# A change to a kernel

A Trainium2 kernel in Tile. Each change is traced through the code before it is run; then its result is given, and at the end why.

## The inputs

From the reference program:

~~~python
D_MODEL = 1024
BATCH = 1
SEQ = 256
DEPTH = 2
GRID_W = 64
CTX_LEN = 256
N_MOD = 9
D_FF = 2816
CONV_CH = D_MODEL
CONV_K = 31
DN_DK = 128
DN_DV = 128
DN_HEADS = D_MODEL // 128
DN_HK = DN_HEADS * DN_DK
DN_HV = DN_HEADS * DN_DV
SHORT_K = 3
CHUNK = 64
EPS = 1e-6
O_CONV = 0
O_QKV = O_CONV + 2 * CONV_CH
O_Z = O_QKV + 2 * DN_HK + DN_HV
O_AB = O_Z + DN_HV
O_GATE = O_AB + 4 * DN_HEADS
N_IN = O_GATE + 2 * D_MODEL
kernel_name = "hybrid_conformer_gdn_prefix_dit"
_drawn_inputs = setup_inputs
def setup_inputs(seed: int = 0) -> dict:
    key = jax.random.key(seed)
    ks = jax.random.split(key, 32)
    def nrm(k, shape, scale=1.0):
        return scale * jax.random.normal(k, shape, jnp.float32)
    dt = jnp.exp(jax.random.uniform(ks[20], (DEPTH, 2, DN_HEADS), jnp.float32, math.log(1e-3), math.log(1e-1)))
    return {
        "x": nrm(ks[0], (BATCH, SEQ, D_MODEL)),
        "c": nrm(ks[1], (BATCH, D_MODEL)),
        "ctx": nrm(ks[2], (BATCH, CTX_LEN, D_MODEL)),
        "c_ctx": nrm(ks[3], (D_MODEL,)),
        "ada_w": nrm(ks[4], (DEPTH, D_MODEL, N_MOD * D_MODEL), 0.5 * D_MODEL ** -0.5),
        "ada_b": nrm(ks[5], (DEPTH, N_MOD * D_MODEL), 0.02),
        "ffn1_norm": 1.0 + nrm(ks[6], (DEPTH, D_MODEL), 0.1),
        "ffn1_w13": nrm(ks[7], (DEPTH, D_MODEL, 2 * D_FF), D_MODEL ** -0.5),
        "ffn1_w2": nrm(ks[8], (DEPTH, D_FF, D_MODEL), D_FF ** -0.5),
        "mix_norm": 1.0 + nrm(ks[9], (DEPTH, D_MODEL), 0.1),
        "w_in": nrm(ks[10], (DEPTH, D_MODEL, N_IN), D_MODEL ** -0.5),
        "conv_dw": nrm(ks[11], (DEPTH, CONV_K, CONV_CH), CONV_K ** -0.5),
        "conv_dw_b": nrm(ks[12], (DEPTH, CONV_CH), 0.02),
        "conv_ln_g": 1.0 + nrm(ks[13], (DEPTH, CONV_CH), 0.1),
        "conv_ln_b": nrm(ks[14], (DEPTH, CONV_CH), 0.02),
        "conv_proj": nrm(ks[15], (DEPTH, CONV_CH, D_MODEL), CONV_CH ** -0.5),
        "dn_short": nrm(ks[16], (DEPTH, SHORT_K, 2 * DN_HK + DN_HV), SHORT_K ** -0.5),
        "dn_a_log": jnp.log(jax.random.uniform(ks[17], (DEPTH, 2, DN_HEADS), jnp.float32, 1.0, 16.0)),
        "dn_dt_bias": dt + jnp.log(-jnp.expm1(-dt)),
        "dn_onorm": 1.0 + nrm(ks[18], (DEPTH, DN_DV), 0.1),
        "dn_proj": nrm(ks[19], (DEPTH, DN_HV, D_MODEL), DN_HV ** -0.5),
        "w_out": nrm(ks[21], (DEPTH, D_MODEL, D_MODEL), D_MODEL ** -0.5),
        "ffn2_norm": 1.0 + nrm(ks[22], (DEPTH, D_MODEL), 0.1),
        "ffn2_w13": nrm(ks[23], (DEPTH, D_MODEL, 2 * D_FF), D_MODEL ** -0.5),
        "ffn2_w2": nrm(ks[24], (DEPTH, D_FF, D_MODEL), D_FF ** -0.5),
        "final_norm": 1.0 + nrm(ks[25], (D_MODEL,), 0.1),
    }
def setup_inputs(seed=0):
    import zlib
    import numpy as np
    out = dict(_drawn_inputs(seed))
    spreads = {}
    factors = {'ctx': 3.493,
     'c_ctx': 5.927,
     'conv_dw_b': 8.0,
     'conv_ln_g': 3.167,
     'conv_ln_b': 8.0,
     'dn_onorm': 3.675,
     'ffn2_norm': 2.708}
    for name, (base, spread) in spreads.items():
        noise = np.random.default_rng([zlib.crc32(name.encode()), seed]).standard_normal(out[name].shape)
        drawn = base * np.exp(spread * noise) if base else spread * noise
        out[name] = __import__('jax').numpy.asarray(drawn.astype(out[name].dtype))
    for name, factor in factors.items():
        out[name] = (out[name] * factor).astype(out[name].dtype)
    return out
~~~

## The kernel

This version passes the check below. Parts that the changes do not touch are left out, as marked.

~~~python
from contextlib import ExitStack
from itertools import chain
from types import SimpleNamespace
import numpy as np
import concourse.bacc as _bacc
import concourse.bass as bass
from concourse import bass_utils, mybir
from concourse.masks import make_identity, make_lower_triangular, make_upper_triangular
from concourse.tile import TileContext
F32 = mybir.dt.float32
F32R = mybir.dt.float32r
AF = mybir.ActivationFunctionType
ALU = mybir.AluOpType
PSUM = bass.MemoryType.PSUM
DRAM = bass.MemoryType.DRAM
D, KT, DFF, FT, H = 1024, 8, 2816, 22, 8
T = 512
EPS = 1e-6
FULL = slice(0, T)
STREAM = (slice(0, 256), slice(256, 512))
PLAN = ((0, 2, 3, 4, 4, 5, 6, 7, 9, 11, 15, 15, 16, 16), (13, 14, 15, 16, 17, 18, 24, 24, 24, 24, 24, 24, 24, 24))
MERGE = ((19, 1), (28, 2))
CP = (1000, 0)
def blk(b):
    return slice(32 * b, 32 * b + 32)
class Rows(list):
    def __getitem__(self, i):
        return list.__getitem__(self, i[1])[i[0], i[2]] if isinstance(i, tuple) else list.__getitem__(self, i)
class Net:
    def __init__(self, ctx, tc, a, out):
        self.tc, self.nc, self.a, self.out = tc, tc.nc, a, out
        nc = tc.nc
        pool = lambda name, bufs, **kw: ctx.enter_context(tc.tile_pool(name=name, bufs=bufs, **kw))
# ... lines 34 to 36 left out
        self.rawp = pool("rawp", 3)
# ... lines 38 to 45 left out
        cst = lambda name, n=128: self.cp.tile([128, n], F32, name=name)
        self.ident = cst("ident")
        make_identity(nc, self.ident)
        self.ones = cst("ones")
        nc.vector.memset(self.ones, 1.0)
        self.mhalf = cst("mhalf", 16)
        nc.vector.memset(self.mhalf, -0.5)
# ... lines 53 to 61 left out
    def left(self, name, bufs=1):
        return self.tc.tile_pool(name=name, bufs=bufs, side="left", reuse_waits="tile")
    def right(self, name, bufs=1):
        return self.tc.tile_pool(name=name, bufs=bufs, side="right", reuse_waits="tile")
    def psm(self):
        return self.pm.tile([128, 512], F32, tag="pm", name="pm")
    def psx(self):
        return self.px.tile([128, 512], F32, tag="px", name="px")
    def w512(self, name):
        return self.wk.tile([128, 512], F32, tag="w512", name=name, bufs=4)
    def background(self):
        self.credit += self.rate
        while self.bg and self.credit >= 1:
            self.credit -= 1
            self.bg.pop(0)()
    def beside(self, jobs, calls):
        self.bg, self.rate, self.credit = jobs, len(jobs) / calls, 0.0
    def split(self, hi, lo, x):
        nc = self.nc
        nc.scalar.activation(out=hi, in_=x, func=AF.Copy)
        nc.vector.tensor_tensor(out=lo, in0=x, in1=hi.bitcast(F32), op=ALU.subtract)
    def weights(self, src, nk, pool=None):
        nc = self.nc
        raw = self.rawp.tile([128, 8, 128], F32, tag="raw", name="raw")
        nc.sync.dma_start(out=raw[:, :nk, :], in_=src.rearrange("(k p) m -> p k m", p=128))
        kw = dict(bufs=4) if pool else {}
        hi, lo = ((pool or self.wp).tile([128, 8, 128], F32R, tag=t, name=t, **kw) for t in ("whi", "wlo"))
        with self.tc.high_priority():
            self.split(hi[:, :nk, :], lo[:, :nk, :], raw[:, :nk, :])
        self.background()
        return hi, lo
    def column(self, src, col):
        nk, k0, out = src.shape[0] // 128, 0, []
        for g in ([8] if nk == 8 else [8, 7, 7]):
            out.append((self.weights(src[k0 * 128:(k0 + g) * 128, col:col + 128], g), k0, g))
            k0 += g
        return out
    def mm3(self, ps, w, x, tok, n=None):
        nc = self.nc
        n = n or w[-1][1] + w[-1][2]
        for (wh, wl), k0, g in w:
            for j in range(g):
                k = k0 + j
                for p, (u, v) in enumerate(((wh, x[0]), (wh, x[1]), (wl, x[0]))):
                    nc.tensor.matmul(ps, lhsT=u[:, j, :], rhs=v[:, k, tok], start=k == 0 and p == 0, stop=k == n - 1 and p == 2)
    def project(self, src, col, x, tok):
        ps = self.psm()
        w = self.column(src, col)
        self.mm3(ps[:, tok], w, x, tok)
        return ps
    def project_halves(self, specs, x, after=None):
        ps = [self.psm() for _ in specs]
        ws = [self.column(src, col) for src, col in specs]
        for s, st in enumerate(STREAM):
            for p, w in zip(ps, ws):
                self.mm3(p[:, st], w, x, st)
            if after:
                after(s, ps)
        return ps
    def rows_to_cols(self, pieces, name, bufs=None):
        nc = self.nc
        tot = sum(p.shape[0] // 128 for p in pieces)
        rows = self.w512("rows")[:, :128]
        r = 0
        for p in pieces:
            m = p.shape[0] // 128
            self.small.dma_start(out=rows[r:r + m, :], in_=p.rearrange("(r c) -> r c", c=128))
            r += m
        ps = self.psx()
        nc.tensor.transpose(ps[:, :tot], rows[:tot, :], self.ident[:tot, :tot])
        cols = self.vp.tile([128, tot], F32, tag=name, name=name, **({} if bufs is None else dict(bufs=bufs))) if bufs != 0 else self.w512(name)[:, :tot]
        nc.vector.tensor_copy(out=cols, in_=ps[:, :tot])
        return cols
    def start(self, pool):
        nc, a = self.nc, self.a
        self.h = self.hp.tile([128, KT, T], F32, tag="h", name="h")
        xs, ss = [], self.sp.tile([128, 4], F32, tag="ss", name="ss", bufs=1)
        for t in range(4):
            src = (a["ctx"], a["x"])[t // 2][0]
            x = pool.tile([128, 1024], F32, tag="tok", name="xtok")
            nc.scalar.dma_start(out=x, in_=src[(t % 2) * 128:(t % 2) * 128 + 128, :])
            xs.append(x)
        self.decay, self.dtb = (self.cp.tile([128, 2, 2, 8], F32, name=n) for n in ("decay", "dtb"))
        flat = lambda t: t.rearrange("p l d h -> p (l d h)")
        for t, src in ((self.decay, "dn_a_log"), (self.dtb, "dn_dt_bias")):
            nc.sync.dma_start(out=flat(t), in_=a[src].rearrange("l d h -> (l d h)").partition_broadcast(128))
        nc.scalar.activation(out=flat(self.decay), in_=flat(self.decay), func=AF.Exp)
        nc.vector.tensor_scalar(out=flat(self.decay), in0=flat(self.decay), scalar1=-1.0, scalar2=None, op0=ALU.mult)
        g = self.rows_to_cols([a["c_ctx"], a["c"][0], a["final_norm"]], "gcols", 1)
        self.final = g[:, 16:24]
        self.sc = self.cp.tile([128, 8, 32], F32, name="sc")
        nc.vector.memset(self.sc, 0.0)
        nc.scalar.activation(out=self.sc[:, :, 0:2].rearrange("p k s -> p s k"),
                             in_=g[:, 0:16].rearrange("p (s k) -> p s k", s=2), func=AF.Silu)
        for t, x in enumerate(xs):
            junk = pool.tile([128, 1024], F32, tag="junk", name="junk", bufs=1)
            nc.scalar.activation(out=junk, in_=x, func=AF.Square, accum_out=ss[:, t:t + 1])
            for q in range(2):
                ps = self.psx()
                for j in range(4):
                    k = q * 4 + j
                    nc.tensor.transpose(ps[:, j * 128:(j + 1) * 128], x[:, k * 128:(k + 1) * 128], self.ident)
                nc.vector.tensor_copy(out=self.h[:, q * 4:q * 4 + 4, t * 128:(t + 1) * 128],
                                      in_=ps.rearrange("p (j t) -> p j t", j=4))
        return self.token_pow(ss, D)
    def layer(self, l):
        nc, a, vp = self.nc, self.a, self.vp
        y = SimpleNamespace(l=l)
        v = self.rows_to_cols([a[n][l] for n in ("ffn1_norm", "mix_norm", "ffn2_norm", "conv_dw_b", "conv_ln_g",
                                                 "conv_ln_b", "dn_onorm", "ada_b")], "v1")
        y.gn = [v[:, 0:8], v[:, 8:16], v[:, 16:24]]
        y.dwb, y.lng, y.lnb, y.onorm, y.adab = v[:, 24:32], v[:, 32:40], v[:, 40:48], v[:, 48:49], v[:, 49:121]
        y.mods = vp.tile([128, 9, 8, 2], F32, tag="mods", name="mods")
        y.nA = vp.tile([128, 3, 8, 2], F32, tag="nA", name="nA")
        y.gate = vp.tile([128, 3, 8, 2], F32, tag="gate", name="gate")
        return y
    def mixer_vectors(self, y):
        nc, a, vp = self.nc, self.a, self.vp
        y.dns = self.rows_to_cols([a["dn_short"][y.l].rearrange("t c -> (t c)")], "dns", 1)
        dw = a["conv_dw"][y.l]
        y.cdw = vp.tile([128, 31, 8], F32, tag="cdw", name="cdw", bufs=1)
        for t0, nt in ((0, 16), (16, 15)):
            c = self.rows_to_cols([dw[t0:t0 + nt].rearrange("t c -> (t c)")], "cdwp", 0)
            nc.vector.tensor_scalar(out=y.cdw[:, t0:t0 + nt, :].rearrange("p t k -> p (t k)"), in0=c, scalar1=0.5,
                                    scalar2=None, op0=ALU.mult)
    def modulation(self, y, mods, ps, k0, n, src):
        nc = self.nc
        sb = self.w512("adas")[:, :n]
        nc.scalar.activation(out=sb, in_=ps[:, :n], func=AF.Copy)
        pt = self.psx()
        for j in range(n // 128):
            nc.tensor.transpose(pt[:, j * 128:(j + 1) * 128], sb[:, j * 128:(j + 1) * 128], self.ident)
        v = src(pt[:, :n])
        g, nj = v.shape[1], v.shape[2]
        for i in range(g):
            m, r = (mods[0], i) if len(mods) == 1 else (mods[i], 0)
            ks = slice(k0 + r * nj, k0 + (r + 1) * nj)
            b = y.adab[:, m * 8 + ks.start:m * 8 + ks.stop]
            nc.vector.tensor_tensor(out=y.mods[:, m, ks], in0=v[:, i], in1=b.unsqueeze(2).to_broadcast([128, nj, 2]), op=ALU.add)
        for m in mods:
            q, r = divmod(m, 3)
            n = nj if len(mods) > 1 else g * nj
            ks = slice(k0, k0 + n)
            if r == 1:
                nc.vector.scalar_tensor_tensor(out=y.nA[:, q, ks], in0=y.mods[:, m, ks], scalar=1.0,
                                               in1=y.gn[q][:, ks].unsqueeze(2).to_broadcast([128, n, 2]), op0=ALU.add, op1=ALU.mult)
            if r == 2:
                nc.vector.tensor_scalar(out=y.gate[:, q, ks], in0=y.mods[:, m, ks], scalar1=0.5, scalar2=None, op0=ALU.mult)
    def ada_now(self, y, part, pool):
        nc = self.nc
        w = self.a["ada_w"][y.l]
        ps = self.psx()
        for k in (0, 4):
            for m in range(2):
                c0 = m * 1024 + part * 256
                wt = pool.tile([128, 4, 256], F32, tag="adaw", name="adaw", bufs=10)
                nc.sync.dma_start(out=wt, in_=w[k * 128:(k + 4) * 128, c0:c0 + 256].rearrange("(k p) c -> p k c", p=128))
                for i in range(4):
                    for j in range(2):
                        g = 2 * m + j
                        nc.tensor.matmul(ps[32 * g:32 * g + 32, :128], lhsT=self.sc[:, k + i, :], rhs=wt[:, i, j * 128:(j + 1) * 128],
                                         start=k + i == 0, stop=k + i == 7, tile_position=(0, 32 * g))
        return lambda: self.modulation(y, (0, 1), ps, 2 * part, 128, lambda pt: pt.rearrange("p (g j r) -> p g j r", g=2, j=2)[:, :, :, 0:2])
    def ada(self, y, mods):
        nc = self.nc
        w = self.a["ada_w"][y.l]
        def job(m, r, k, st):
            wt = self.rawp.tile([128, 2, 512], F32, tag="raw", name="adaw")
            c0 = m * 1024 + r * 512
            nc.sync.dma_start(out=wt, in_=w[k * 128:(k + 2) * 128, c0:c0 + 512].rearrange("(k p) c -> p k c", p=128))
            if k == 0:
                st.acc = self.bgp.tile([128, 2, 512], F32, tag="aacc", name="aacc")
            for j in range(2):
                for s in range(2):
                    c = self.sc[:, k + j, s:s + 1]
                    if k + j == 0:
                        nc.vector.tensor_scalar(out=st.acc[:, s], in0=wt[:, j], scalar1=c, scalar2=None, op0=ALU.mult)
                    else:
                        nc.vector.scalar_tensor_tensor(out=st.acc[:, s], in0=wt[:, j], scalar=c, in1=st.acc[:, s], op0=ALU.mult, op1=ALU.add)
            if k == 6:
                if r == 0:
                    st.ps = self.psx()
                for s in range(2):
                    g = 2 * s + r
                    nc.tensor.matmul(st.ps[32 * g:32 * g + 32, :], lhsT=self.ones[:, :32], rhs=st.acc[:, s],
                                     start=True, stop=True, tile_position=(0, 32 * g))
                if r == 1:
                    self.modulation(y, (m,), st.ps, 0, 512, lambda pt: pt.rearrange("p (j s g r) -> p g j s r", j=4, s=2, g=2)[:, :, :, :, 0])
        jobs = []
        for m in mods:
            st = SimpleNamespace()
            jobs += [lambda m=m, r=r, k=k, st=st: job(m, r, k, st) for r in range(2) for k in (0, 2, 4, 6)]
        return jobs
    def sums(self):
        self.all = self.wk.tile([128, 512], F32, tag="acc", name="acc", bufs=1)
        self.acc = [self.all[:, st] for st in STREAM]
    def sq_add(self, m, s):
        nc = self.nc
        if m == 0:
            nc.scalar.activation(out=self.acc[s], in_=self.h[:, 0, STREAM[s]], func=AF.Square)
            return
        t = self.wk.tile([128, 256], F32, tag="sq", name="sq", bufs=2)
        nc.scalar.activation(out=t, in_=self.h[:, m, STREAM[s]], func=AF.Square)
        nc.vector.tensor_tensor(out=self.acc[s], in0=self.acc[s], in1=t, op=ALU.add)
    def token_rstd(self, acc, count, ps=None):
        nc = self.nc
        nt = acc.shape[-1] // 128
        ps = ps or self.psx()
        for t in range(nt):
            nc.tensor.matmul(ps[:, t:t + 1], lhsT=acc[:, t * 128:(t + 1) * 128], rhs=self.ones[:, 0:1], start=True, stop=True)
        return self.token_pow(ps[:, :nt], count)
    def token_pow(self, ss, count):
        nc = self.nc
        nt = ss.shape[-1]
        ms = self.sp.tile([128, 4], F32, tag="ms", name="ms")
        nc.vector.tensor_scalar(out=ms[:, :nt], in0=ss, scalar1=1.0 / count, scalar2=EPS, op0=ALU.mult, op1=ALU.add)
        rs = self.sp.tile([128, 4], F32, tag="rs", name="rs")
        nc.gpsimd.tensor_tensor(out=rs[:, :nt], in0=ms[:, :nt], in1=self.mhalf[:, :nt], op=ALU.pow)
        return rs[:, :nt]
    def spread(self, rs):
        bc = self.psx()
        for t in range(rs.shape[-1]):
            self.nc.tensor.matmul(bc[:, t * 128:(t + 1) * 128], lhsT=rs[:, t:t + 1].to_broadcast([128, 128]), rhs=self.ident,
                                  start=True, stop=True)
        return bc
    def rstd(self, acc, count):
        return self.spread(self.token_rstd(acc, count))
    def open_norm(self):
        self.np_ctx = ExitStack()
        pool = self.np_ctx.enter_context(self.right("np"))
        self.n = (pool.tile([128, KT, T], F32R, name="nh"), pool.tile([128, KT, T], F32R, name="nl"))
    def norm(self, y, q, s, bc=None, ks=range(KT)):
        nc = self.nc
        nh, nl = self.n
        st = STREAM[s]
        bc = bc if bc is not None else self.rstd(self.acc[s], D)[:, :256]
        for k in ks:
            t1 = self.wk.tile([128, 256], F32, tag="t1", name="t1", bufs=3)
            nc.vector.scalar_tensor_tensor(out=t1, in0=self.h[:, k, st], scalar=y.nA[:, q, k, s:s + 1], in1=bc,
                                           op0=ALU.mult, op1=ALU.mult)
            B = y.mods[:, 3 * q, k, s:s + 1]
            nc.scalar.activation(out=nh[:, k, st], in_=t1, func=AF.Identity, bias=B)
            nc.vector.scalar_tensor_tensor(out=nl[:, k, st], in0=t1, scalar=B, in1=nh[:, k, st].bitcast(F32),
                                           op0=ALU.add, op1=ALU.subtract)
    def update_h(self, y, q, ps, m, s):
        st = STREAM[s]
        self.nc.vector.scalar_tensor_tensor(out=self.h[:, m, st], in0=ps[:, st], scalar=y.gate[:, q, m, s:s + 1],
                                            in1=self.h[:, m, st], op0=ALU.mult, op1=ALU.add)
        self.sq_add(m, s)
    def residual(self, y, q, w, x, streams, nxt, group):
        tok = FULL if len(streams) == 2 else STREAM[1]
        last = KT - group if len(streams) == 2 else KT
        self.sums()
        for m in range(last):
            ps = self.project(w, m * 128, x, tok)
            for s in streams:
                self.update_h(y, q, ps, m, s)
            if not nxt:
                self.out_tile(m)
        if nxt:
            self.open_norm()
        if last == KT:
            if nxt:
                self.norm(*nxt, 1)
            return
        def after(s, ps):
            for m in range(last, KT):
                self.update_h(y, q, ps[m - last], m, s)
            if nxt:
                self.norm(*nxt, s)
        self.project_halves([(w, m * 128) for m in range(last, KT)], x, after)
    def ffn(self, y, q, streams, nxt, jobs, ahead=()):
        nc = self.nc
        name = "ffn1" if q == 0 else "ffn2"
        w13, w2 = self.a[name + "_w13"][y.l], self.a[name + "_w2"][y.l]
        tok = FULL if len(streams) == 2 else STREAM[1]
        x, xctx = self.n, self.np_ctx
        self.beside(jobs, 64)
        with self.left("gp") as gp, self.left("bgp") as self.bgp:
            gh = gp.tile([128, FT, T], F32R, name="gh")
            gl = gp.tile([128, FT, T], F32R, name="gl")
            ahead = list(ahead)
            if len(streams) == 2 and not ahead:
                ahead = self.project_halves([(w13, 0), (w13, DFF), (w13, 128)], x)
            for f in range(FT):
                pa = ahead.pop(0) if ahead else self.project(w13, f * 128, x, tok)
                pb = ahead.pop(0) if ahead else self.project(w13, DFF + f * 128, x, tok)
                t = self.w512("silu")[:, tok]
                nc.scalar.activation(out=t, in_=pa[:, tok], func=AF.Silu)
                nc.vector.tensor_tensor(out=t, in0=t, in1=pb[:, tok], op=ALU.mult)
                self.split(gh[:, f, tok], gl[:, f, tok], t)
            xctx.close()
            self.residual(y, q, w2, (gh, gl), streams, nxt, 1)
    def short_conv(self, y, ps, m, tok, outs):
        nc = self.nc
        w = [y.dns[:, j * 24 + m:j * 24 + m + 1] for j in range(3)]
        t = self.w512("sconv")
        d3 = t[:, tok].rearrange("p (s t) -> p s t", t=256)
        x = ps[:, tok].rearrange("p (s t) -> p s t", t=256)
        nc.scalar.activation(out=t[:, tok], in_=ps[:, tok], func=AF.Copy, scale=w[1])
        nc.vector.scalar_tensor_tensor(out=d3[:, :, 1:], in0=x[:, :, :255], scalar=w[0], in1=d3[:, :, 1:], op0=ALU.mult, op1=ALU.add)
        nc.vector.scalar_tensor_tensor(out=d3[:, :, :255], in0=x[:, :, 1:], scalar=w[2], in1=d3[:, :, :255], op0=ALU.mult, op1=ALU.add)
        for out, o in outs or [(t[:, tok], tok)]:
            nc.scalar.activation(out=out, in_=t[:, o], func=AF.Silu)
        return t
    def cols(self, name):
        return self.sp.tile([128, 2, 4, 8], F32, tag="tk_" + name, name=name, bufs=1)
    def decays(self, y, ps):
        nc, sp = self.nc, self.sp
        flat = lambda x: x.rearrange("p d t h -> p (d t h)")
        ab = self.w512("ab")
        nc.vector.tensor_copy(out=ab[:32, :], in_=ps[:32, :])
        pt = self.psx()
        for t in range(4):
            nc.tensor.transpose(pt[:, t * 32:(t + 1) * 32], ab[:32, t * 128:(t + 1) * 128], self.ident[:32, :32])
        pv = pt[:, :128].rearrange("p (t x d h) -> p x d t h", t=4, x=2, d=2)
        x, g, e = self.cols("x"), self.cols("g"), self.cols("e")
        y.beta = self.cols("beta")
        nc.vector.tensor_tensor(out=x, in0=pv[:, 0], in1=self.dtb[:, y.l].unsqueeze(2).to_broadcast([128, 2, 4, 8]), op=ALU.add)
        for d in range(2):
            nc.scalar.activation(out=y.beta[:, d], in_=pv[:, 1, d], func=AF.Tanh, scale=0.5)
        nc.vector.tensor_scalar(out=flat(y.beta), in0=flat(y.beta), scalar1=0.5, scalar2=0.5, op0=ALU.mult, op1=ALU.add)
        nc.vector.scalar_tensor_tensor(out=flat(e), in0=flat(x), scalar=-1.0, in1=flat(x), op0=ALU.mult, op1=ALU.min)
        nc.scalar.activation(out=flat(e), in_=flat(e), func=AF.Exp)
        nc.scalar.activation(out=flat(e), in_=flat(e), func=AF.Ln, bias=self.ones[:, 0:1])
        nc.vector.scalar_tensor_tensor(out=flat(x), in0=flat(x), scalar=0.0, in1=flat(e), op0=ALU.max, op1=ALU.add)
        nc.vector.tensor_tensor(out=g, in0=x, in1=self.decay[:, y.l].unsqueeze(2).to_broadcast([128, 2, 4, 8]), op=ALU.mult)
        yield
        pg = self.psx()
        for d in range(2):
            nc.tensor.matmul(pg[:, d * 32:(d + 1) * 32], lhsT=self.tri[d], rhs=flat(g)[:, d * 32:(d + 1) * 32], start=True, stop=True)
        nc.tensor.matmul(pg[:, 64:128], lhsT=self.ones, rhs=flat(g), start=True, stop=True)
        y.gc = gc = x
        gl, y.egc, y.egl, y.kd = e, self.cols("egc"), self.cols("egl"), self.cols("kd")
        nc.vector.tensor_copy(out=flat(gc), in_=pg[:, :64])
        nc.vector.tensor_copy(out=flat(gl), in_=pg[:, 64:128])
        nc.scalar.activation(out=flat(y.egc), in_=flat(gc), func=AF.Exp)
        nc.scalar.activation(out=flat(y.egl), in_=flat(gl), func=AF.Exp)
        nc.vector.tensor_tensor(out=flat(gl), in0=flat(gl), in1=flat(gc), op=ALU.subtract)
        nc.scalar.activation(out=flat(y.kd), in_=flat(gl), func=AF.Exp)
        yield
        y.rows = []
        for j, v in enumerate((gc, y.egc)):
            ps = self.psx()
            nc.tensor.transpose(ps[:64, :128], flat(v), self.ident)
            sb = self.w512("gr")[:64, :128]
            nc.vector.tensor_copy(out=sb, in_=ps[:64, :128])
            dr = self.dp.tile([64, 128], F32, name=f"grow{y.l}{j}")
            nc.sync.dma_start(out=dr, in_=sb)
            y.rows.append(dr)
    def decay_matrices(self, y, R):
        nc = self.nc
# ... lines 414 to 426 left out
    def inverse_norms(self, y, ss):
# ... lines 428 to 432 left out
        else:
            nc.vector.tensor_copy(out=sb[:64, :256], in_=ss[:64, :256])
            nc.vector.tensor_copy(out=sb[:, 256:], in_=ss[:, 256:])
        pt = self.psx()
        r, u = self.cols("r"), self.cols("g")
        y.rk, y.rq = r[:, 0], r[:, 1]
        for t in range(4):
            np_ = 128 if both or t >= 2 else 64
            nc.tensor.transpose(pt[:, t * 128:t * 128 + np_], sb[:np_, t * 128:(t + 1) * 128], self.ident[:np_, :np_])
        pv = pt.rearrange("p (t x q r) -> p x t q r", t=4, x=2, q=2)
        if not both:
            nc.vector.memset(u[:, 1, 0:2], 1.0)
        for x_, (s1, s2) in enumerate(((1.0, EPS), (128.0, 128.0 * EPS))):
            t0 = 0 if both or x_ == 0 else 2
            for q in range(2):
                nc.vector.tensor_scalar(out=u[:, x_, t0:, q * 4:q * 4 + 4], in0=pv[:, x_, t0:, q, 0:4],
                                        scalar1=s1, scalar2=s2, op0=ALU.mult, op1=ALU.add)
        flat = lambda x: x.rearrange("p d t h -> p (d t h)")
        w = self.cols("e")
        r, u, w = flat(r), flat(u), flat(w)
# ... lines 453 to 458 left out
        y.nb, y.ns = self.cols("nb"), self.cols("ns")
        two = lambda x: x.rearrange("p d t h -> p d (t h)")
        nc.vector.tensor_tensor(out=y.beta, in0=y.beta, in1=rkb, op=ALU.mult)
        nc.vector.scalar_tensor_tensor(out=two(y.nb), in0=two(y.beta), scalar=-1.0, in1=two(rkb), op0=ALU.mult, op1=ALU.mult)
        nc.vector.tensor_tensor(out=y.ns, in0=y.nb, in1=y.egc, op=ALU.mult)
    def gram(self, y, R, K, Q, pool, psp):
        nc = self.nc
        for t in range(4):
# ... lines 467 to 469 left out
            if need_q:
                pt = pool.tile([128, 2, 8, 128], F32, tag="m8", name="pt")
            for h2 in range(4):
                ps = self.psx()
                for j in range(2):
                    h = h2 * 2 + j
# ... lines 476 to 480 left out
                for x in ((1, 0) if need_q else (0,)):
                    src = ps[:, x * 256:x * 256 + 256].rearrange("p (h i) -> p h i", h=2).unsqueeze(1).to_broadcast([128, 2, 2, 128])
                    nc.vector.tensor_tensor(out=pt[:, :, hs, :] if x else e, in0=src, in1=e, op=ALU.mult)
            if need_q:
                nc.sync.dma_start(out=psp[t], in_=pt.rearrange("p d h i -> p (d h i)"))
    def solve(self, y, R, pool):
        nc = self.nc
        dv = nc.vector
        m8 = lambda name: pool.tile([128, 2, 32, 32], F32, tag="m8", name=name)
        nbu = self.sp.tile([128, 2, 32], F32, tag="nbu", name="nbu", bufs=1)
        dv.transpose(out=nbu.rearrange("p d i -> p (d i)"), in_=y.nb.rearrange("p d t h -> p (d t h)"))
        G = m8("G")
# ... lines 493 to 497 left out
        M = m8("M")
# ... lines 499 to 502 left out
        X = m8("X")
        nc.gpsimd.memset(X, 0.0)
        dv.memset(X.rearrange("p d a b -> p d (a b)")[:, :, 0:1024:33], 1.0)
        for k in range(31):
            r, c = 31 - k, k + 1
            tmp = [pool.tile([128, 256], F32, tag=f"tmp{d}", name="tmp", bufs=1)[:, :r * c].rearrange("p (r c) -> p r c", r=r)
# ... lines 509 to 514 left out
        XT = m8("XT")
# ... lines 516 to 518 left out
    def merge_blocks(self, y, R, X, XT, pool, xpool, beside):
        nc = self.nc
        dv = nc.vector
        XN = xpool.tile([128, 32, 64], F32, name="XN")
        XB = xpool.tile([128, 2, 32, 32], F32, name="XB")
# ... lines 524 to 531 left out
        Y = pool.tile([128, 32, 64], F32, tag="m8", name="Y")
        nbf = y.nb.rearrange("p d t h -> p (d t h)")
        bm = self.sp.tile([128, 2, 32], F32, tag="bm", name="bm", bufs=1)
        for d in range(2):
# ... lines 536 to 539 left out
            nc.gpsimd.tensor_copy(out=bm[hs, 1], in_=nbf[hs, d * 32:(d + 1) * 32])
        at = lambda d, u: (R[u // 16], d, (u % 16) // 8, u % 8)
        def Rb(d, u, p, c):
            r, d, t, h = at(d, u)
            return r[p, d, t, h, c]
        pairs = ((0, 0, 1), (0, 2, 3), (1, 1, 0), (1, 3, 2))
        for g in range(2):
            py = self.psx()
            for v in range(16):
                u = g * 16 + v
# ... lines 550 to 555 left out
        for g in range(2):
            px, pn = self.psx(), self.psx()
            for v in range(16):
                u = g * 16 + v
# ... lines 560 to 580 left out
        for g in range(4):
            py = self.psx()
            for v in range(8):
                u = g * 8 + v
                for d in range(2):
                    F, S = half[d], half[1 - d]
# ... lines 587 to 592 left out
        for g in range(4):
            px = self.psx()
            for v in range(8):
                u = g * 8 + v
                for d in range(2):
                    F, S = half[d], half[1 - d]
# ... lines 599 to 601 left out
            for d in range(2):
                F, S = half[d], half[1 - d]
                nc.scalar.activation(out=R[g // 2][F, d, g % 2, :, S], in_=px[F, :].rearrange("p (v j) -> p v j", j=64), func=AF.Copy)
    def scan(self, y, S, R, K, qsp, V, o, psp, pool, beside):
        nc = self.nc
        tile = lambda name, bufs: pool.tile([128, 4, 128], F32, tag=name, name=name, bufs=bufs)
        four = lambda p: p.rearrange("p (h k) -> p h k", h=4)
        jobs = []
        for st in range(2):
            for step in range(2):
                for q, d in ((0, 0), (0, 1), (1, 0), (1, 1)):
                    tt = step if d == 0 else 1 - step
                    jobs.append(SimpleNamespace(st=st, q=q, d=d, tt=tt, t=2 * st + tt, step=step, tok=slice(tt * 128, (tt + 1) * 128),
                                                hs=slice(q * 4, q * 4 + 4), first=st == 0 and step == 0, last=st == 1 and step == 1,
                                                need_o=y.l == 0 or st == 1))
        def prepare(g):
            g.bv = tile("bv", 4)
            nc.vector.tensor_tensor(out=g.bv, in0=four(V[:, g.t, g.q * 512:g.q * 512 + 512]),
                                    in1=y.beta[:, g.d, g.t, g.hs].unsqueeze(2).to_broadcast([128, 4, 128]), op=ALU.mult)
        def load(g):
            if not g.last:
                g.kd = tile("kd", 2)
                pk = self.psx()
                for j in range(4):
                    nc.tensor.transpose(pk[:, j * 128:(j + 1) * 128], K[g.st][:, g.q * 4 + j, g.tok], self.ident)
# ... lines 627 to 629 left out
            if g.need_o:
                g.pt = tile("pt", 2)
                nc.sync.dma_start(out=g.pt.rearrange("p h i -> p (h i)"), in_=psp[g.t][:, g.d * 1024 + g.q * 512:g.d * 1024 + g.q * 512 + 512])
                if not g.first:
                    g.qt, q = tile("qt", 2), tile("q", 1)
# ... lines 635 to 639 left out
        def residue(g):
            if g.first:
                return
            p = self.psm()
            for j in range(4):
                h = g.q * 4 + j
                nc.tensor.matmul(p[:, j * 128:(j + 1) * 128], lhsT=K[g.st][:, h, g.tok], rhs=S[g.d][:, h, :], start=True, stop=True)
            for j in range(4):
                h = g.q * 4 + j
                nc.vector.scalar_tensor_tensor(out=g.bv[:, j, :], in0=p[:, j * 128:(j + 1) * 128], scalar=y.ns[:, g.d, g.t, h:h + 1],
                                               in1=g.bv[:, j, :], op0=ALU.mult, op1=ALU.add)
        def values(g):
            p = self.psm()
            for j in range(4):
                nc.tensor.matmul(p[:, j * 128:(j + 1) * 128], lhsT=R[g.st][:, g.d, g.tt, g.q * 4 + j, :], rhs=g.bv[:, j, :], start=True, stop=True)
            g.vn = g.bv
            nc.scalar.activation(out=g.vn, in_=four(p), func=AF.Copy)
        def update(g):
            if not g.last:
                p = self.psx()
                for j in range(4):
                    nc.tensor.matmul(p[:, j * 128:(j + 1) * 128], lhsT=g.kd[:, j, :], rhs=g.vn[:, j, :], start=True, stop=True)
            if g.need_o:
                po = self.psx()
                for j in range(4):
                    c = po[:, j * 128:(j + 1) * 128]
                    if not g.first:
                        nc.tensor.matmul(c, lhsT=g.qt[:, j, :], rhs=S[g.d][:, g.q * 4 + j, :], start=True, stop=False)
                    nc.tensor.matmul(c, lhsT=g.pt[:, j, :], rhs=g.vn[:, j, :], start=g.first, stop=True)
                if g.step == 0:
                    nc.scalar.activation(out=o[:, g.t, g.hs, :], in_=four(po), func=AF.Copy)
# ... lines 671 to 686 left out
    def conv(self, y, glu, ysp, ysum, pool, tok):
        nc = self.nc
        ctx = tok.start == 0
        for k in range(KT):
            x = pool.tile([128, 8, 94], F32, tag="cx", name="cx")
# ... lines 692 to 703 left out
            o = pool.tile([128, 512], F32, tag="cy", name="cy")
# ... lines 705 to 716 left out
    def conv_norm(self, y, ysp, ysum, tok, tile, yh, yl):
        nc = self.nc
        pm = self.psx()
        nc.tensor.matmul(pm[:, tok], lhsT=self.ones, rhs=ysum[:, tok], start=True, stop=True)
        mean = tile("h", 6, "mean", F32)[:, tok]
        nc.vector.tensor_scalar(out=mean, in0=pm[:, tok], scalar1=1.0 / D, scalar2=None, op0=ALU.mult)
        acc, ts = ysum[:, tok], []
        for k in range(KT):
            if k % 4 == 0:
                yield
            t = tile("l", k, "yc", F32)[:, tok]
            ts.append(t)
            nc.sync.dma_start(out=t, in_=ysp[k][:, tok])
            nc.vector.tensor_tensor(out=t, in0=t, in1=mean, op=ALU.subtract)
            if k == 0:
                nc.scalar.activation(out=acc, in_=t, func=AF.Square)
            else:
                q = self.w512("ysq")[:, tok]
                nc.scalar.activation(out=q, in_=t, func=AF.Square)
                nc.vector.tensor_tensor(out=acc, in0=acc, in1=q, op=ALU.add)
        yield
        bc = self.rstd(acc, D)
        r = tile("h", 7, "yr", F32)[:, tok]
        nc.scalar.activation(out=r, in_=bc[:, :tok.stop - tok.start], func=AF.Copy)
        for k in range(KT):
# ... lines 742 to 745 left out
            nc.scalar.activation(out=t, in_=t, func=AF.Silu, bias=y.lnb[:, k:k + 1])
            yh.append(tile("h", k, "yh", F32R))
            yl.append(tile("l", k, "yl", F32R))
            self.split(yh[k][:, tok], yl[k][:, tok], t)
        yield
    def out_norm(self, y, o, s, zsp, oh, ol):
        nc = self.nc
        st, ts = STREAM[s], slice(2 * s, 2 * s + 2)
        so = self.sp.tile([128, 2, 8], F32, tag="so", name="so")
        for q in range(2):
            hs = slice(4 * q, 4 * q + 4)
            for tt in range(2):
                for h in range(4 * q, 4 * q + 4):
                    sq = self.wk.tile([128, 256], F32, tag="sq", name="osq", bufs=2)[:, :128]
# ... lines 760 to 767 left out
            for h in range(4 * q, 4 * q + 4):
                z = self.wk.tile([128, 256], F32, tag="t1", name="z", bufs=3)
                nc.sync.dma_start(out=z, in_=zsp[h][:, st])
                ps = self.psx()
                for tt in range(2):
                    nc.tensor.transpose(ps[:, tt * 128:(tt + 1) * 128], o[:, 2 * s + tt, h, :], self.ident)
                nc.vector.scalar_tensor_tensor(out=z, in0=ps[:, :256], scalar=y.onorm, in1=z, op0=ALU.mult, op1=ALU.mult)
                self.split(oh[:, h, st], ol[:, h, st], z)
    def mixer(self, y, nxt):
# ... lines 777 to 780 left out
        dram = lambda name, cols: self.dp.tile([128, cols], F32, name=f"{name}_{l}")
# ... lines 782 to 786 left out
        stacks = {n: ExitStack() for n in ("conv", "k", "m8", "q", "xn", "o", "post", "scan", "oh", "m")}
        opn = lambda n, side, bufs=1: stacks[n].enter_context(side(n, bufs))
        kp = opn("k", self.left)
        R = [kp.tile([128, 2, 2, 8, 128], F32, name=f"R{s}") for s in range(2)]
        K = [kp.tile([128, 8, 256], F32, name=f"K{s}") for s in range(2)]
        m8 = opn("m8", self.left, 2)
        qp = opn("q", self.left)
        Q = [qp.tile([128, 8, 256], F32, name=f"Q{s}") for s in range(2)]
# ... lines 795 to 805 left out
        nc.sync.dma_start(out=hsp, in_=self.h.rearrange("p k t -> p (k t)"))
        ss = self.psx()
        def sums(r, sq4, sqs):
            for g, tk in enumerate(sqs):
                nc.tensor.matmul(ss[32 * g:32 * g + 32, tk], lhsT=self.sel[:, 31 - r:63 - r], rhs=sq4[:, g, tk],
                                 start=r == 0, stop=r == 3, tile_position=(0, 32 * g))
        wait = []
        for r in range(4):
            sq4 = m8.tile([128, 4, 512], F32, tag="m8", name="sq4")
            sqs = []
            for kq, h in ((0, r), (0, r + 4), (1, r), (1, r + 4)):
# ... lines 817 to 821 left out
                for v, st in outs:
                    nc.scalar.activation(out=sq4[:, len(sqs), st], in_=v, func=AF.Square)
                sqs.append(tk)
                if len(sqs) == 2 and wait:
                    sums(*wait.pop())
            wait.append((r, sq4, sqs))
        def gate(dst, col, fn, sc, k):
            ps = self.project(w_in, col + k * 128, x, tok)
            t_ = self.w512("gz")
            nc.scalar.activation(out=t_[:, tok], in_=ps[:, tok], func=fn, scale=sc)
            nc.scalar.dma_start(out=dst[k][:, tok], in_=t_[:, tok])
        def value(h):
            ps = self.project(w_in, 4096 + h * 128, x, FULL)
            late.append((h, self.short_conv(y, ps, 16 + h, FULL, None)))
            if len(late) > 2:
                v_tokens(*late.pop(0))
        def v_tokens(h, vt):
            pt = self.psx()
            for t in range(4):
                nc.tensor.transpose(pt[:, t * 128:(t + 1) * 128], vt[:, t * 128:(t + 1) * 128], self.ident)
            if h == 0:
                V.append(self.hp.tile([128, 4, 1024], F32, tag="h", name="V"))
            nc.scalar.activation(out=V[0][:, :, h * 128:(h + 1) * 128], in_=pt.rearrange("p (t c) -> p t c", t=4), func=AF.Copy)
        V, late = [], []
        todo = [lambda args=(dst, col, fn, sc, k): gate(*args)
                for dst, col, fn, sc in ((zsp, 5120, AF.Silu, 1.0), (asp, 6176, AF.Tanh, 0.5), (bsp, 7200, AF.Tanh, 0.5))
                for k in range(KT)] + [lambda h=h: value(h) for h in range(H)]
        def some(n):
            for _ in range(min(n, len(todo))):
                todo.pop(0)()
# ... lines 852 to 858 left out
        X, XT = self.solve(y, R, m8)
        before, every = MERGE[l]
        some(before - 2)
        points = iter(range(12))
        self.merge_blocks(y, R, X, XT, m8, opn("xn", self.left), lambda: some(next(points) % every == 0))
        some(len(todo))
        for args in late:
            v_tokens(*args)
        ysum = self.wk.tile([128, 512], F32, tag="acc", name="ysum", bufs=1)
        with self.tc.high_priority(offset=CP[l]):
# ... lines 869 to 873 left out
        o = opn("o", self.right).tile([128, 4, 8, 128], F32, name="o")
        post = opn("post", self.right)
        ytile = lambda part, k, name, dt: post.tile([128, T], dt, tag=f"{part}{k}", name=name)
        yh, yl = Rows(), Rows()
        spool = opn("scan", self.right)
        S = [spool.tile([128, 8, 128], F32, name=f"S{d}") for d in range(2)]
        def load(src, name):
            t_ = self.w512(name)
            nc.sync.dma_start(out=t_[:, tok], in_=src[:, tok])
            return t_[:, tok]
        oh, ol, mh, ml = [None] * 4
        def branch(m, gate, w, parts, last):
            g, other = load(gate[m], "g"), load(msp[m], "other") if last else None
            ps = self.project(w[l], m * 128, parts, tok)
            nc.vector.scalar_tensor_tensor(out=g, in0=g, scalar=1.0, in1=ps[:, tok], op0=ALU.add, op1=ALU.mult)
            if last:
                nc.vector.tensor_tensor(out=g, in0=g, in1=other, op=ALU.add)
                self.split(mh[:, m, tok], ml[:, m, tok], g)
            else:
                nc.sync.dma_start(out=msp[m][:, tok], in_=g)
        norm = self.conv_norm(y, ysp, ysum, tok, ytile, yh, yl)
        step = lambda: next(norm)
        conv = [lambda m=m: branch(m, asp, a["conv_proj"], (yh, yl), l == 1) for m in range(KT)]
        dn = [lambda m=m: branch(m, bsp, a["dn_proj"], (oh, ol), l == 0) for m in range(KT)]
        beside = {}
        for i, f in zip(PLAN[l], [step] * 6 + conv):
            beside.setdefault(i, []).append(f)
        self.scan(y, S, R, K, qsp, V[0], o, psp, spool, beside)
        stacks["scan"].close()
        stacks["k"].close()
        self.h = self.hp.tile([128, KT, T], F32, tag="h", name="h")
        nc.sync.dma_start(out=self.h.rearrange("p k t -> p (k t)"), in_=hsp)
        op, mpool = opn("oh", self.left), opn("m", self.left)
        oh, ol = (op.tile([128, KT, T], F32R, name=nm) for nm in ("oh", "ol"))
        mh, ml = (mpool.tile([128, KT, T], F32R, name=nm) for nm in ("mh", "ml"))
# ... lines 909 to 918 left out
    def out_tile(self, m):
        nc = self.nc
        if m == 0:
            self.last = [[self.psx() for _ in range(2)] for _ in range(2)]
        o = self.wk.tile([128, 256], F32, tag="t1", name="fin", bufs=3)
        nc.vector.tensor_scalar(out=o, in0=self.h[:, m, STREAM[1]], scalar1=self.final[:, m:m + 1], scalar2=None, op0=ALU.mult)
        for t in range(2):
            nc.tensor.transpose(self.last[t][m // 4][:, m % 4 * 128:m % 4 * 128 + 128], o[:, t * 128:(t + 1) * 128], self.ident)
    def finish(self):
        nc = self.nc
        rs = self.token_rstd(self.acc[1], D, self.psm())
        for t in range(2):
            for g in range(2):
                y = self.w512("fin")
                if g:
                    nc.vector.tensor_scalar(out=y, in0=self.last[t][g], scalar1=rs[:, t:t + 1], scalar2=None, op0=ALU.mult)
                else:
                    nc.scalar.activation(out=y, in_=self.last[t][g], func=AF.Copy, scale=rs[:, t:t + 1])
                (nc.sync, nc.scalar)[g].dma_start(out=self.out[0, t * 128:(t + 1) * 128, g * 512:(g + 1) * 512], in_=y)
def build(ctx, tc, a, out):
    net = Net(ctx, tc, a, out)
    with net.left("start", 4) as pool:
# ... lines 941 to 950 left out
        def product(i, part):
            ks = slice(2 * part, 2 * part + 2)
            net.mm3(first[i], [([w[:, ks] for w in ws[i]], 2 * part, 2)], net.n, FULL, 8)
        for part in range(4):
            c = (0, DFF, 128, DFF + 128)[part]
            ws.append(net.weights(w13[:, c:c + 128], 8, pool))
            for k in (2 * part, 2 * part + 1):
                for s in range(2):
# ... lines 959 to 967 left out
    def vectors(y, jobs):
        return jobs[:12] + [lambda: net.mixer_vectors(y)] + jobs[12:]
    net.ffn(y[0], 0, (0, 1), (y[0], 1), vectors(y[0], net.ada(y[0], range(2, 9))), first)
    net.mixer(y[0], (y[0], 2))
# ... lines 972 to 977 left out
ORDER = ("x", "c", "ctx", "c_ctx", "ada_w", "ada_b", "ffn1_norm", "ffn1_w13", "ffn1_w2", "mix_norm", "w_in", "conv_dw",
         "conv_dw_b", "conv_ln_g", "conv_ln_b", "conv_proj", "dn_short", "dn_a_log", "dn_dt_bias", "dn_onorm", "dn_proj",
         "w_out", "ffn2_norm", "ffn2_w13", "ffn2_w2", "final_norm")
def kernel(**inputs):
    arrays = {n: np.ascontiguousarray(np.asarray(inputs[n])) for n in ORDER}
    nc = _bacc.Bacc("TRN2", target_bir_lowering=False, num_devices=1)
    aps = {n: nc.dram_tensor(n + "_in", v.shape, mybir.dt.from_np(v.dtype), kind="ExternalInput").ap()
           for n, v in arrays.items()}
    out = nc.dram_tensor("out_0_dram", arrays["x"].shape, F32, kind="ExternalOutput").ap()
    with TileContext(nc) as tc:
        with ExitStack() as ctx:
            build(ctx, tc, aps, out)
    r = bass_utils.run_bass_kernel_spmd(nc, [{n + "_in": v for n, v in arrays.items()}], core_ids=[0])
    return r.results[0]["out_0_dram"]
~~~

## The check

Each version is built for the chip and then run in the instruction-level simulator with its race detector on. The run must end, and the outputs must be finite and agree with the reference within bounds. A version can fail by a data race, a semaphore race, a deadlock, NaN or inf, wrong values, a read of memory that it has not written, or a refusal by the build. The simulator fills memory that was never written with NaN and refuses most reads of bytes that still belong to an earlier tile. Tile gives a tile its slot at its first write; tiles of one tag take their slots in the order in which the code first writes them, while other ready work may be reordered; a deadlock over slots is found when the kernel is built.

## Change 1, to the kernel above

~~~diff
--- before.py
+++ after.py
@@ -231,6 +231,7 @@
             nc.sync.dma_start(out=wt, in_=w[k * 128:(k + 2) * 128, c0:c0 + 512].rearrange("(k p) c -> p k c", p=128))
             if k == 0:
                 st.acc = self.bgp.tile([128, 2, 512], F32, tag="aacc", name="aacc")
+                st.accs.append(st.acc)
             for j in range(2):
                 for s in range(2):
                     c = self.sc[:, k + j, s:s + 1]
@@ -238,18 +239,15 @@
                         nc.vector.tensor_scalar(out=st.acc[:, s], in0=wt[:, j], scalar1=c, scalar2=None, op0=ALU.mult)
                     else:
                         nc.vector.scalar_tensor_tensor(out=st.acc[:, s], in0=wt[:, j], scalar=c, in1=st.acc[:, s], op0=ALU.mult, op1=ALU.add)
-            if k == 6:
-                if r == 0:
-                    st.ps = self.psx()
-                for s in range(2):
-                    g = 2 * s + r
-                    nc.tensor.matmul(st.ps[32 * g:32 * g + 32, :], lhsT=self.ones[:, :32], rhs=st.acc[:, s],
+            if k == 6 and r == 1:
+                ps = self.psx()
+                for g in range(4):
+                    nc.tensor.matmul(ps[32 * g:32 * g + 32, :], lhsT=self.ones[:, :32], rhs=st.accs[g % 2][:, g // 2],
                                      start=True, stop=True, tile_position=(0, 32 * g))
-                if r == 1:
-                    self.modulation(y, (m,), st.ps, 0, 512, lambda pt: pt.rearrange("p (j s g r) -> p g j s r", j=4, s=2, g=2)[:, :, :, :, 0])
+                self.modulation(y, (m,), ps, 0, 512, lambda pt: pt.rearrange("p (j s g r) -> p g j s r", j=4, s=2, g=2)[:, :, :, :, 0])
         jobs = []
         for m in mods:
-            st = SimpleNamespace()
+            st = SimpleNamespace(accs=[])
             jobs += [lambda m=m, r=r, k=k, st=st: job(m, r, k, st) for r in range(2) for k in (0, 2, 4, 6)]
         return jobs
     def sums(self):
~~~

### Trace

1. The diff, hunk by hunk.
 - Hunk 1, in `job` at `k == 0`: `st.accs.append(st.acc)` keeps a handle to each `aacc` tile ([128, 2, 512] F32, pool `self.bgp`). It issues no instruction.
 - Hunk 2, at `k == 6`: the two matmuls issued for each `r` go away. Four matmuls at `k == 6 and r == 1` replace them. They write one `psx` bank at partitions 32g and read `st.accs[g % 2][:, g // 2]`. `modulation` now receives the local `ps`.
 - Hunk 3: `st = SimpleNamespace(accs=[])`, one list per `m`.

2. Names and list contents. For each `m` the job order is r = 0 with k = 0, 2, 4, 6, then r = 1 with k = 0, 2, 4, 6. `append` runs at (r0, k0) and (r1, k0), so by (r1, k6) the list holds two handles: accs[0] for r = 0 and accs[1] for r = 1. Nothing is indexed before it is appended. All eight lambdas of one `m` share one `st`, and each `m` has its own.

3. Does each group receive the same data as before? The old code used g = 2*s + r, with rhs `acc` of that r at `[:, s]`.
 - g = 0: accs[0][:, 0], so r 0, s 0.
 - g = 1: accs[1][:, 0], so r 1, s 0.
 - g = 2: accs[0][:, 1], so r 0, s 1.
 - g = 3: accs[1][:, 1], so r 1, s 1.
 All four mappings equal the old ones, and the rearrange inside `modulation` is unchanged. If the instructions could run, the values would be the same.

4. Operands. lhsT `self.ones[:, :32]` is [128, 32] and rhs is [128, 512] F32. The output is 32 partitions by 512 fp32, which is 2 KiB and one bank. `tile_position=(0, 32 * g)` agrees with the output's start partition. Each matmul starts and stops its own group in its own 32-partition quadrant. The Trainium skill (PSUM) puts the cleared zero region at bank times written quadrants, so the four starts do not clear each other's bits. All rows are contracted from partition 0, so no differing row tiles meet in the bank. This part is legal.

5. PSUM lifetime. Before, `st.ps` was held from (r0, k6) to (r1, k6), across other users of `psx`. Now the bank is first written and drained inside one job. For m = 3 in the first `ffn`, `jobs[:12]` ends after (r0, k6) of m = 3 and then comes `mixer_vectors`, which takes several `psx` tiles. The new form holds no bank over that job. Pressure on `px` only falls.

6. SBUF lifetime of `aacc`. How many slots does the tag have? The pool is opened by `with self.left("gp") as gp, self.left("bgp") as self.bgp:`. The helper is `def left(self, name, bufs=1)`, which passes `bufs=bufs`. The tile call is `self.bgp.tile([128, 2, 512], F32, tag="aacc", name="aacc")` and gives no `bufs` of its own. The tag therefore has one slot, and every `aacc` tile shares it.

7. First trip under the old code, m = 2.
 - (r0, k0): `tensor_scalar` writes acc A, which takes the slot. The k = 2, 4, 6 jobs accumulate in it.
 - (r0, k6): two matmuls read A. They are A's last accesses, so A's release depends only on work already issued.
 - (r1, k0): `tensor_scalar` writes acc B after that release.
 The removed matmuls were what ended A's life before B began.

8. First trip under the new code, m = 2.
 - (r0, k0): A takes slot 0. (r0, k6) finishes the accumulation and no matmul reads it.
 - (r1, k0): `tensor_scalar(out=st.acc[:, 0], ...)` is B's first write. It needs slot 0, which A still holds.
 - (r1, k6): matmul g = 0 reads A, g = 1 reads B, g = 2 reads A, g = 3 reads B.
 A's release depends on all its accessors, g = 0 and g = 2 included. B's first write waits for that release. Matmul g = 1 needs B's finished values, which come after B's first write.

9. Could the scheduler break this by moving the readers of A ahead? Matmul g = 0 needs only A, `ones` and a `px` bank, so nothing in B stands before it. Matmul g = 2 is a different case: it writes the same `ps` bank as g = 1 and comes after it in code. Two TensorE instructions on one bank are kept in queue order by the dependency tracking, so g = 2 stays behind g = 1. The skill's PSUM page likewise has matmul writes landing in issue order. The chain is then: B's first write, after A's release, after g = 2, after g = 1, after B's last accumulation, after B's first write. That is a closed cycle.

10. Would the cycle remain if the tracker let disjoint quadrants pass? Then g = 0 and g = 2 would have to be hoisted over all four r = 1 jobs and over the foreground matmuls between them. Their `px` tile would also have to take its bank early. The printed lines do not rule that out by themselves, so this is the one residual doubt. It needs the tracker to treat same-bank TensorE writes as independent.

11. Does the program reach this point? The first `net.ffn` gets `net.ada(y[0], range(2, 9))`: 7 * 8 = 56 jobs, plus `mixer_vectors`, 57 in all. `beside(jobs, 64)` gives a rate of about 0.89 per `weights` call, so the fifth job, (r1, k0) of m = 2, is popped on about the sixth call. The residual part alone makes 8 * 3 = 24 calls, so it is certainly traced. The middle trip m = 5 and the last m = 8 repeat the pattern. Between them, A of m + 1 waits for B of m, which is harmless since B's readers precede it.

12. What else stalls behind B? The `raw` tag has three slots shared by `adaw` and `weights`. The `adaw` tile of (r1, k0) is read by the blocked `tensor_scalar` and is never released. The next `adaw` tiles are held the same way, so the foreground `weights` tiles run out of slots too. The stall spreads to the main matmuls.

13. Weighing. Values, shapes, quadrants and PSUM use are all correct. The fault is in SBUF: two `aacc` tiles must live together in a tag of one slot, and the older is released only after its readers, one of which, g = 2, is ordered behind the newer's data. It is met at m = 2 in the first `ffn`. A wait for a slot precedes any overwrite, so neither a race nor stale data comes first. The forecast is a slot deadlock, reported while the kernel is built.

Verdict before the run: it deadlocks (chance of passing: 4 in 100).

### Result

The version deadlocked.

~~~text
DeadlockException: Deadlock detected!
Tile aacc_822 (needed by I-823, InstTensorScalarPtr from kernel.py::239) is waiting for a slot of tag 'aacc' (without tag= or offset=, a tile's tag is its name) of pool 'bgp' (bufs=1); all of that tag's slots are held by aacc_663.
Tile raw_936 (needed by I-937, InstDMACopy from kernel.py::86) is waiting for a slot of tag 'raw' (without tag= or offset=, a tile's tag is its name) of pool 'rawp' (bufs=3); all of that tag's slots are held by adaw_820, adaw_863, adaw_900.
If the tiles on a line above must be live at the same time, raise bufs= for their tag or give some of them another tag.
  line 985, in kernel: with TileContext(nc) as tc:
~~~

## Trying a fix

Steps 6 and 8 found this fault: `aacc_822` is the r = 1 accumulator that I-823 writes first, and `aacc_663` is the r = 0 one holding the only slot. Step 12 covers `raw_936`. Both accumulators must live together, so their tag needs two slots.

~~~diff
--- before.py
+++ after.py
@@ -231,5 +231,5 @@
             nc.sync.dma_start(out=wt, in_=w[k * 128:(k + 2) * 128, c0:c0 + 512].rearrange("(k p) c -> p k c", p=128))
             if k == 0:
-                st.acc = self.bgp.tile([128, 2, 512], F32, tag="aacc", name="aacc")
+                st.acc = self.bgp.tile([128, 2, 512], F32, tag="aacc", name="aacc", bufs=2)
                 st.accs.append(st.acc)
             for j in range(2):
~~~

With two slots, the r = 1 accumulator starts without waiting for the r = 0 one, and the four matmuls then release both. The next `m` waits only for matmuls issued earlier, so no cycle remains. The added slot costs 4 KiB per partition beside `gh` and `gl` at 88 KiB and the norm pair at 32 KiB. Several pool sizes are left out, so an overflow of SBUF is the main risk; it seems the less likely outcome. Chance of passing: 76 in 100.

The patched version passed the check.

The run confirms that two `aacc` slots remove the deadlock and that the added 4 KiB per partition fits; the patched version was not run on a chip. The patch cures the fault for the check, adds no order and keeps all four matmuls in one job. It gives up only that space. The fit was open in the forecast, since several pool sizes are left out. No other printed place needs the mend.

## Why change 1 failed

The rule, from the code and the build's message, is that tiles of one tag that must be live together need that many slots. For `aacc` the count comes from the helper's default, `left(self, name, bufs=1)`, because neither `self.left("bgp")` nor the tile call gives its own `bufs`.

Before the change, the two matmuls issued at each `k == 6` were the last readers of one accumulator and came before the next one's first write, so one slot was enough.

On a chip. The build stops while the instructions are being ordered, so no program exists and nothing reaches a chip.

The trace in hindsight. The forecast was right, and steps 6 to 8 decided it; they hold, and so do the counts of step 11.

The result settles step 10's doubt as to outcome: the readers of the older tile were not both moved ahead. It does not name the edge that held them. TensorE's queue order, as in step 9, is the likely one. Step 12's prediction that the stall spreads to `weights` is confirmed by the second line of the message.

To carry over. When a change moves the readers of a pool tile later, past the first write of the next tile of the same tag, count the tiles that are then live together against that tag's `bufs`: the tile call's own value if it gives one, else the value passed where the pool is opened, else the default of the helper that opens it.
